# A change to a kernel

A Trainium2 kernel in raw Bass. Each change is traced through the code before it is run; then its result is given, and at the end why.

## The inputs

From the reference program:

~~~python
D_MODEL = 2048
BATCH = 1
SEQ = 256
DEPTH = 1
MIX_WIDTH = D_MODEL
ATTN_WIDTH = MIX_WIDTH // 2
SSM_WIDTH = MIX_WIDTH - ATTN_WIDTH
ATTN_HEAD_DIM = 128
ATTN_HEADS = ATTN_WIDTH // ATTN_HEAD_DIM
MOBA_BLOCK = 256
MOBA_TOPK = 3
Q_CHUNK = 32
SSM_HEAD_DIM = 64
SSM_HEADS = SSM_WIDTH // SSM_HEAD_DIM
SSM_GROUPS = 2
SSM_HEADS_PER_GROUP = SSM_HEADS // SSM_GROUPS
SSM_STATE = 128
SSM_CONV = 4
SSD_CHUNK = 128
XBC_WIDTH = SSM_WIDTH + 2 * SSM_GROUPS * SSM_STATE
IN_COLS = 3 * ATTN_WIDTH + SSM_WIDTH + XBC_WIDTH + SSM_HEADS
SPLIT_POINTS = (ATTN_WIDTH, 2 * ATTN_WIDTH, 3 * ATTN_WIDTH,
                3 * ATTN_WIDTH + SSM_WIDTH, 3 * ATTN_WIDTH + SSM_WIDTH + XBC_WIDTH)
D_FF = 5632
FFN_CONV = 3
EPS = 1e-6
ATTN_WIDTH_2 = D_MODEL // 2
HEAD_DIM_ATTN = 128
N_HEADS_ATTN = ATTN_WIDTH_2 // HEAD_DIM_ATTN
DILATION_PATTERNS = ((128, 1), (512, 4), (2048, 16))
RET_WIDTH = D_MODEL // 2
N_HEADS_RET = 4
RET_V_DIM = RET_WIDTH // N_HEADS_RET
RET_CHUNK = 128
def setup_inputs(seed=0):
    out = dict(first_inputs(seed))
    for name, value in second_inputs(seed + 1).items():
        if name != "x":
            out[name + "_2"] = value
    return out
def setup_inputs(seed=0):
    import zlib
    import numpy as np
    out = dict(_drawn_inputs(seed))
    spreads = {}
    factors = {'norm1_w': 2.876,
     'q_norm_w': 8.0,
     'k_norm_w': 8.0,
     'ssm_conv_b': 3.1,
     'ssm_norm_w': 4.646,
     'norm2_w': 4.511,
     'ffn_conv_b': 4.483,
     'norm_gain_2': 8.0,
     'b_ada_2': 4.977,
     'ret_decay_logit_f_2': 21.984,
     'final_gain_2': 23.03,
     'ret_decay_logit_b_2': 26.032}
    for name, (base, spread) in spreads.items():
        noise = np.random.default_rng([zlib.crc32(name.encode()), seed]).standard_normal(out[name].shape)
        drawn = base * np.exp(spread * noise) if base else spread * noise
        out[name] = __import__('jax').numpy.asarray(drawn.astype(out[name].dtype))
    for name, factor in factors.items():
        out[name] = (out[name] * factor).astype(out[name].dtype)
    return out
~~~

## The kernel

This version passes the check below. Parts that the changes do not touch are left out, as marked.

~~~python
from contextlib import ExitStack
import concourse.bass as bass
from concourse import mybir
F32 = mybir.dt.float32
F32R = mybir.dt.float32r
ALU = mybir.AluOpType
ACT = mybir.ActivationFunctionType
AX_X = mybir.AxisListType.X
P = 128
S = 256
D = 2048
DT = D // P
EPS = 1e-6
SCALE = float(P) ** -0.5
HEADS = 8
SSM_HEADS = 16
FF_TILES = 44
FF_GROUPS = FF_TILES // 4
RET_HEADS = 4
RAW = 8
SPLIT = 4
LEAD = 4
B_IN, B_OUT, B_FF = 0, 11, 15
B_IN2 = B_FF + 3 * FF_GROUPS
B_OUT2 = B_IN2 + 14
BLOCKS = B_OUT2 + 4
G_IN, G_OUT, G_FF = 0, 11, 15
# ... lines 28 to 30 left out
NORMS = (58, 61, 64, 67, 74, 75, 76, 77)
# ... lines 32 to 34 left out
CONVERTED = (80, 81, 82, 83, 87, 91)
OUT_TILES = [8, 9, 10, 11, 12, 13, 14, 15, 0, 1, 2, 3, 4, 5, 6, 7]
OUT_UNITS = ([(0, k) for k in range(5)] + [(1, k) for k in range(5)] + [(0, 5), (1, 5)] + [(0, 6), (0, 7), (1, 6), (1, 7)]
             + [(2, k) for k in range(8)] + [(3, k) for k in range(8)])
def head_tile(low, high, h):
    return low + h if h < 4 else high + h - 4
X_PARTS = ((0, 2), (2, 4), (4, 8), (8, 12), (12, 16))
COLS = dict(norm1=16, norm2=16, ssm_norm=8, q_norm=1, k_norm=1, gain2=16, final=16, b_ada=48,
# ... lines 43 to 47 left out
N_PARAMS = _n
ADA_TILES = 3 * D // P
ADA_STEP = 4
ADA_FIRST = ADA_TILES - ADA_STEP * (FF_GROUPS - 1)
def build(nc, xT, weights, w_dt, w_ada, c_rows, params, const1, const2, rows, outT):
    ctx = ExitStack()
    with ctx:
        at = [(nc.sbuf_base + 127) // 128 * 128]
        def place(name, shape, dtype=F32, offset=None):
            size = 4
            for n in shape[1:]:
                size *= n
            if offset is None:
                offset = at[0]
                at[0] += (size + 31) // 32 * 32
            t = nc.alloc_sbuf_tensor_at(name, shape, dtype, offset=offset)
            return t, offset + (size + 31) // 32 * 32
        def sem(name):
            return ctx.enter_context(nc.semaphore(name))
        X, _ = place("X", [P, DT, S])
        raw, _ = place("raw", [P, RAW, 1024])
        whi, _ = place("whi", [P, SPLIT, 1024], F32R)
        wlo, _ = place("wlo", [P, SPLIT, 1024], F32R)
        at[0] += 192
        gh, _ = place("gh", [P, DT, S], F32R)
        at[0] += 0
        gl, _ = place("gl", [P, DT, S], F32R)
        at[0] += 192
        prm, _ = place("prm", [P, N_PARAMS])
        cst, _ = place("cst", [P, 3 * P + 32])
        rb, _ = place("rb", [P, S])
        small, _ = place("small", [P, 512])
        modT, _ = place("modT", [P, 48])
        ones, ident, tri, ident32 = cst[:, 0:P], cst[:, P:2 * P], cst[:, 2 * P:3 * P], cst[:, 3 * P:]
        ada_at = at[0]
        ada_w, _ = place("ada_w", [P, 2, D])
        c_act, _ = place("c_act", [P, D])
        area = at[0]
        QKVZ, o = place("QKVZ", [P, 32, S], offset=area)
        U, o = place("U", [P, 12, S + 3], offset=o)
        mask, o = place("mask", [P, 3 * P], offset=o)
        conv_acc, _ = place("conv_acc", [P, 4, S], offset=o)
        SB1, o = place("SB1", [P, 2, 2, S], offset=o)
        PTS1, o = place("PTS1", [P, 2, 2, S], offset=o)
        VS1, o = place("VS1", [P, 2, 2, P], offset=o)
        assert o <= nc.sbuf_usable_end, (o, nc.sbuf_usable_end)
        EM, e = place("EM", [P, SSM_HEADS, 3, P], offset=ada_at)
        HSQ, o1 = place("HSQ", [P, 2, 2, S], offset=ada_at)
        HRT, _ = place("HRT", [P, 2, 2, S], offset=o1)
        assert e <= area
        ACUM, _ = place("ACUM", [SSM_HEADS, 3, P], offset=area + 1024 * Q0)
        SQX1, _ = place("SQX1", [P, 2, 4, S], offset=area + 1024 * Q0)
        late = area + 1024 * Q1
        wdt, o = place("wdt", [P, DT, 32], offset=late)
        DTG, o = place("DTG", [P, S], offset=o)
        DTW, o = place("DTW", [P, 6, S + 8], offset=o)
        XD, o = place("XD", [P, 2, D // 2], offset=late)
        CB, o = place("CB", [P, 2, 3, P], offset=o)
        assert o <= area + 1024 * 32
        SQY = [buf[:, :, :, :].rearrange("p a b s -> p (a b) s") for buf in (PTS1, SB1)]
        YB = VS1[:, :, :, :].rearrange("p a b s -> p a (b s)")
        UG, o = place("UG", [P, 4, S + 2], offset=area)
        UV, o = place("UV", [P, 4, S + 2], offset=o)
        CG, o = place("CG", [P, 4, S], offset=o)
# ... lines 112 to 117 left out
        TH, _ = place("TH", [P, 8, S], offset=area)
# ... lines 119 to 126 left out
        SQR = c2[:, 2:4, :, :]
        SQX4, _ = place("SQX4", [P, 2, 4, S], offset=ada_at)
        PS = ctx.enter_context(nc.psum_tensor("PS", [P, 8, 512], F32))
        def col(name, i=0, n=1):
            return prm[:, AT[name] + i:AT[name] + i + n]
        own = PS[:, 4:8, 0:S]
        rcol = small[:, 228:232].rearrange("p (k c) -> p k c", k=2)
        SQUARES, SUMS = (0, 4, 8, 15), (0, 3, 6, 7)
        late_par = ((G_IN2 - 1) % 2, (G_OUT2 + 3) % 2)
        def near_tile(k, t):
            return CG[:, t, :] if k == 2 else SQX4[:, 1, t, :]
        TURNS = (3, 5, 7, 9, 11, 13, 15)
        def spread(k):
            return PS[:, 2 * late_par[k - 2] + 1, 0:S]
        def seen(h, c):
            flat = SB1[:, h % 2, :, :].rearrange("p c d -> p (c d)")
            return flat[:, P:3 * P] if c else flat[:, 0:P]
        def acc_tiles(par):
            return PS[:, 2 * par:2 * par + 2, :].rearrange("p b (t s) -> p (b t) s", t=2)
# ... lines 146 to 151 left out
        s_evac = sem("s_evac")
# ... lines 153 to 161 left out
        s_sp, s_spe, s_spl, s_la = sem("s_sp"), sem("s_spe"), sem("s_spl"), sem("s_la")
        s_nsq, s_nr, s_nrt, s_qk = sem("s_nsq"), sem("s_nr"), sem("s_nrt"), sem("s_qk")
        s_vt, s_sc, s_pt, s_pv = sem("s_vt"), sem("s_sc"), sem("s_pt"), sem("s_pv")
        s_vs, s_exp, s_pts, s_ahi, s_alo = sem("s_vs"), sem("s_exp"), sem("s_pts"), sem("s_ahi"), sem("s_alo")
        s_sb, s_nm, s_pn, s_gated = sem("s_sb"), sem("s_nm"), sem("s_pn"), sem("s_gated")
        s_ac, s_at, s_nb, s_cb, s_cbm = sem("s_ac"), sem("s_at"), sem("s_nb"), sem("s_cb"), sem("s_cbm")
        s_xt, s_xd, s_z = sem("s_xt"), sem("s_xd"), sem("s_z")
        s_r, s_e, s_ex, s_m, s_y, s_yo = sem("s_r"), sem("s_e"), sem("s_ex"), sem("s_m"), sem("s_y"), sem("s_yo")
        s_ysq, s_ysum, s_yrt, s_yn = sem("s_ysq"), sem("s_ysum"), sem("s_yrt"), sem("s_yn")
        s_c, s_adaw = sem("s_c"), [sem("s_adaw0"), sem("s_adaw1")]
        s_ada, s_mt, s_crow = sem("s_ada"), sem("s_mt"), sem("s_crow")
        s_zs = sem("s_zs")
        s_dtr, s_dts, s_or = sem("s_dtr"), sem("s_dts"), sem("s_or")
        s_de, s_dm, s_rvt, s_rvs, s_rsc, s_rm, s_ro = (sem("s_de"), sem("s_dm"), sem("s_rvt"), sem("s_rvs"),
                                                      sem("s_rsc"), sem("s_rm"), sem("s_ro"))
        s_rsq, s_rsum, s_rrt, s_ry, s_rhi = sem("s_rsq"), sem("s_rsum"), sem("s_rrt"), sem("s_ry"), sem("s_rhi")
        s_h, s_fin = sem("s_h"), sem("s_fin")
        s_rows, s_dtg, s_dtc = sem("s_rows"), sem("s_dtg"), sem("s_dtc")
        s_yf, s_rf = sem("s_yf"), sem("s_rf")
        s_zero = sem("s_zero")
        s_tile, s_part = sem("s_tile"), sem("s_part")
        s_fold, s_own, s_near, s_far = sem("s_fold"), sem("s_own"), sem("s_near"), sem("s_far")
        s_rcol, s_icol, s_spread, s_gain = sem("s_rcol"), sem("s_icol"), sem("s_spread"), sem("s_gain")
        s_copy, s_pool = sem("s_copy"), sem("s_pool")
        block = ctx.enter_context(nc.Block())
        @block.sync
        def _(sp):
            for j in range(RAW):
                if j < len(X_PARTS):
                    part = slice(*X_PARTS[j])
                    sp.dma_start(X[:, part, :], xT[:, part, :]).then_inc(s_x[j], 16)
                sp.dma_start(raw[:, j, :], weights[j, :, :]).then_inc(s_raw[j], 16)
            with sp.Fori(1, BLOCKS) as i:
                for j in range(RAW):
                    sp.wait_ge(s_lo, i * RAW + (j + 1 - RAW))
                    sp.dma_start(raw[:, j, :], weights[bass.ds(i * RAW + j, 1), :, :].rearrange("a p n -> (a p) n")
# ... lines 198 to 225 left out
        def _(act):
            links = [0]
            def link(ins):
                links[0] += 1
                ins.then_inc(s_act, 1)
                act.wait_ge(s_act, links[0])
            def split(blk, j):
                blk, j = blk + j // RAW, j % RAW
                act.wait_ge(s_raw[j], blk * 16 + 16)
                act.wait_ge(s_used, blk * RAW + j + 1)
                act.activation(whi[:, j % SPLIT, :], raw[:, j, :], ACT.Copy).then_inc(s_hi, 1)
            def group(blk):
                for j in range(8):
                    split(blk, LEAD + j)
# ... lines 240 to 254 left out
            def gained(t, squared):
                act.wait_ge(s_sq, squared)
                act.activation(X[:, t, :], X[:, t, :], ACT.Copy, scale=col("final", t)).then_inc(s_gain, 1)
            def root(k, n):
                act.wait_ge(s_ss, k + 1)
                act.activation(rb[:, :], PS[:, 4, 0:S], ACT.Sqrt, bias=col("eps"), scale=1.0 / n).then_inc(s_root, 1)
            def column_root(k):
                act.wait_ge(s_ss, k + 1)
                act.activation(rcol[:, k - 2, :], PS[:, 2 * late_par[k - 2], 0:2], ACT.Sqrt, bias=col("eps"),
                               scale=1.0 / D).then_inc(s_rcol, 1)
            def scaled_hi(name, first, end):
                for t in range(first, end):
                    act.activation(gh[:, t, :], X[:, t, :], ACT.Copy, scale=col(name, t)).then_inc(s_gh, 1)
            act.dma_start(prm[:, :], params).then_inc(s_prm, 16)
            act.dma_start(cst[:, :], const1[:, 0:3 * P + 32]).then_inc(s_cst, 16)
            act.wait_ge(s_prm, 16)
            act.activation(small[:, 240:241], col("eps"), ACT.Copy).then_inc(s_warm, 1)
            for u in range(DT // 2):
                for c in range(len(X_PARTS)):
                    if X_PARTS[c][0] == 2 * u:
                        act.wait_ge(s_x[c], 16)
                for t in (2 * u, 2 * u + 1):
                    act.activation(gh[:, t, :], X[:, t, :], ACT.Copy, scale=col("norm1", t)).then_inc(s_gh, 1)
                if u < 4:
                    split(B_IN, u)
# ... lines 280 to 283 left out
            def ssm_base(g, t):
                act.wait_ge(s_evac, G_IN + g + 3)
                if g:
                    act.wait_ge(s_silu, g)
                w = 5 * (4 * g + t)
                act.activation(conv_acc[:, t, :], U[:, 4 * g + t, 3:3 + S], ACT.Identity,
                               bias=col("ssm_conv", w), scale=col("ssm_conv", w + 4)).then_inc(s_base, 1)
            def ssm_silu(g):
                act.wait_ge(s_tap, 12 * (g + 1))
                act.activation(U[:, 4 * g:4 * g + 4, 3:3 + S], conv_acc[:, :, :], ACT.Silu).then_inc(s_silu, 1)
            def gate_silu(buf, at, evac, signal):
                act.wait_ge(s_evac, evac)
                act.activation(buf[:, at:at + 4, :], buf[:, at:at + 4, :], ACT.Silu).then_inc(signal, 1)
            def head_squares(h):
                if h == 0:
                    act.wait_ge(s_ysum, 2)
                if h >= 2:
                    act.wait_ge(s_nr, h - 1)
                act.wait_ge(s_evac, (G_IN + 7 if h < 4 else G_IN + 9) + 2)
                q = head_tile(Q0, Q1, h)
                act.activation(HSQ[:, h % 2, :, :], QKVZ[:, q:q + 5:4, :], ACT.Square).then_inc(s_nsq, 1)
            def head_root(h):
                act.wait_ge(s_nr, h + 1)
                if h >= 2:
                    act.wait_ge(s_qk, 2 * h - 2)
                act.activation(HRT[:, h % 2, :, :], PS[:, 7, :].rearrange("p (c d) -> p c d", c=2), ACT.Sqrt,
                               bias=col("eps"), scale=1.0 / P).then_inc(s_nrt, 1)
            def attention(step, h, layer):
                H = layer * HEADS + h
                SB, PTS, VS = (SB2, PTS2, VS2) if layer else (SB1, PTS1, VS1)
                if step == 4:
                    act.wait_ge(s_vt, H + 1)
                    if H >= 2:
                        act.wait_ge(s_pv, H - 1)
                    act.activation(VS[:, h % 2, :, :], PS[:, 7, 0:S].rearrange("p (c d) -> p c d", c=2),
                                   ACT.Copy).then_inc(s_vs, 1)
                if step == 1:
                    act.wait_ge(s_nm, H + 1)
# ... lines 322 to 326 left out
                if step == 4:
# ... lines 328 to 330 left out
                    if layer:
                        act.activation(PTS[:, h % 2, :, :], PS[:, 5, :].rearrange("p (c d) -> p c d", c=2),
                                       ACT.Copy).then_inc(s_pts, 1)
                    else:
                        act.activation(PTS[:, h % 2, :, :].rearrange("p c d -> p (c d)")[:, 0:3 * P], PS[:, 5, 0:3 * P],
                                       ACT.Copy).then_inc(s_pts, 1)
                if step == 6 and layer == 0:
                    act.wait_ge(s_pv, H + 1)
                    if h < 4:
                        act.activation(QKVZ[:, Q0 + h, :], PS[:, 6, 0:S], ACT.Copy).then_inc(s_ahi, 1)
                    else:
                        act.activation(gh[:, 8 + h, :], PS[:, 6, 0:S], ACT.Copy).then_inc(s_ahi, 1)
                if step == 6 and layer == 1 and h >= 4:
                    act.wait_ge(s_gated, h + 1)
                    act.activation(gh[:, 8 + h, :], QB[:, ZA2 + h, :], ACT.Copy).then_inc(s_ahi, 1)
            def attention_slot(n, b, h0, heads, layer):
                for h in reversed(range(h0, h0 + heads)):
                    step = n - (b + 2 * (h - h0))
                    if 0 <= step < 7:
                        attention(step, h, layer)
            def converted(k, buf, a, b):
                src = a + 2 * k if k < 4 else b + 2 * (k - 4)
                act.activation(gh[:, 2 * k:2 * k + 2, :], buf[:, src:src + 2, :], ACT.Copy).then_inc(s_gh, 1)
            def slot1(n):
                if n < 4:
# ... lines 356 to 371 left out
                if n == 23:
                    act.wait_ge(s_ac, 1)
                    act.activation(ACUM[:, 0:2, :], PS[0:16, 7, S:2 * S].rearrange("p (k l) -> p k l", k=2), ACT.Copy
                                   ).then_inc(s_at, 1)
                    act.activation(ACUM[:, 2, :], PS[0:16, 7, S + P:2 * S], ACT.Copy).then_inc(s_at, 1)
                if n == 78:
                    act.wait_ge(s_crow, 16)
# ... lines 379 to 387 left out
                for g in range(2):
# ... lines 389 to 391 left out
                    if n == 56 + g:
                        act.wait_ge(s_ysum, g + 1)
                        act.activation(YB[:, g, :], PS[:, 6 + g, 0:S], ACT.Sqrt, bias=col("eps"), scale=1.0 / 512
                                       ).then_inc(s_yrt, 1)
                if n in NORMS:
                    head_root(NORMS.index(n))
                if n + 2 in NORMS:
                    head_squares(NORMS.index(n + 2))
# ... lines 400 to 419 left out
            def ffn_base(i, val):
                src, dst = (UV, CV) if val else (UG, CG)
                for t in range(4):
                    k = (i * 4 + t + (FF_TILES if val else 0)) * 4 + AT["ffn_conv"]
                    act.activation(dst[:, t, :], src[:, t, 2:2 + S], ACT.Identity, bias=prm[:, bass.ds(k, 1)],
                                   scale=prm[:, bass.ds(k + 3, 1)]).then_inc(s_fbase, 1)
            def ffn_silu(i):
                act.wait_ge(s_ftap, i * 16 + 8)
                act.activation(CG[:, :, :], CG[:, :, :], ACT.Silu).then_inc(s_fsilu, 1)
            def ffn_hi(i, hi=ah):
                act.wait_ge(s_prod, i + 1)
                act.activation(hi[:, :, :], CG[:, :, :], ACT.Copy).then_inc(s_ah, 1)
            group(B_FF)
            root(1, D)
# ... lines 434 to 484 left out
            def slot2(n):
# ... lines 486 to 498 left out
                for r in range(RET_HEADS):
                    step = n - (RET0 + 2 * r)
                    if step == 0:
# ... lines 502 to 504 left out
                        act.activation(PTS2[:, r % 2, :, :], PS[:, 4, :].rearrange("p (c d) -> p c d", c=2),
                                       ACT.Copy).then_inc(s_rvs, 1)
                    if step == 3:
                        act.wait_ge(s_or, r + 1)
# ... lines 509 to 522 left out
            for n in range(IN2_SLOTS):
                if n >= len(TURNS) - 2:
                    split(B_IN2, LEAD + n)
                if n % 8 == 7:
                    g = n // 8
                    act.wait_ge(s_used, 8 * B_IN2 + n + 1 + SPLIT)
                    act.activation(QB[:, 4 * g:4 * g + 4, :], acc_tiles((G_IN2 + g) % 2), ACT.Copy).then_inc(s_evac, 1)
                slot2(n)
            for s in range(32):
# ... lines 532 to 543 left out
            act.wait_ge(s_spread, 3)
            act.activation(rb[:, :], own[:, 0, :], ACT.Copy).then_inc(s_copy, 1)
        @block.vector
        def _(dve):
            links = [0]
            def link(ins):
                links[0] += 1
                ins.then_inc(s_dve, 1)
                dve.wait_ge(s_dve, links[0])
            def split(blk, j):
                blk, j = blk + j // RAW, j % RAW
                dve.wait_ge(s_hi, blk * RAW + j + 1)
                dve.tensor_tensor(wlo[:, j % SPLIT, :], raw[:, j, :], whi[:, j % SPLIT, :].bitcast(F32),
                                  ALU.subtract).then_inc(s_lo, 1)
            def group(blk):
                for j in range(8):
                    split(blk, LEAD + j)
            def finished(last, grp):
                dve.wait_ge(s_used, last + 1 + SPLIT)
                dve.wait_ge(s_evac, grp + 2)
            def add_to_x(last, grp, par, first):
                finished(last, grp)
                x = X[:, first:first + 4, :]
                dve.tensor_tensor(x, acc_tiles(par), x, ALU.add).then_inc(s_evac, 1)
            def scaled_lo(base, name, first, end):
                for t in range(first, end):
                    dve.wait_ge(s_gh, base + t + 1)
                    dve.scalar_tensor_tensor(gl[:, t, :], X[:, t, :], col(name, t), gh[:, t, :].bitcast(F32),
                                             ALU.mult, ALU.subtract).then_inc(s_gl, 1)
            def sum_chunk(k, c, buf):
                dve.wait_ge(s_sq, SQUARES[k] + c + 1)
                if c > 1:
                    dve.wait_ge(s_sum, SUMS[k] + c - 1)
                dve.tensor_tensor(buf[:, 0, :, :], buf[:, 0, :, :], buf[:, 1, :, :], ALU.add).then_inc(s_sum, 1)
            def fold(k, c, buf):
                dve.wait_ge(s_sum, SUMS[k] + c)
                link(dve.tensor_tensor(buf[:, 0, 0:2, :], buf[:, 0, 0:2, :], buf[:, 0, 2:4, :], ALU.add))
                dve.tensor_tensor(buf[:, 0, 0, :], buf[:, 0, 0, :], buf[:, 0, 1, :], ALU.add).then_inc(s_fold, 1)
            def near(k, t, buf, count):
                dve.wait_ge(s_sq, SQUARES[k] + 4 + t)
                dve.wait_ge(s_near, count)
                dve.wait_ge(s_fold, k + 1)
                dve.tensor_tensor(buf[:, 0, 0, :], buf[:, 0, 0, :], near_tile(k, t), ALU.add).then_inc(s_near, 1)
            def column_inverse(k):
                dve.wait_ge(s_rcol, k - 1)
                dve.reciprocal(rcol[:, k - 2, :], rcol[:, k - 2, :]).then_inc(s_icol, 1)
                dve.wait_ge(s_spread, k - 1)
            def inverse_root(k):
                dve.wait_ge(s_root, k + 1)
                dve.reciprocal(rb[:, :], rb[:, :]).then_inc(s_rb, 1)
# ... lines 594 to 596 left out
            for u in range(DT // 2):
                for t in (2 * u, 2 * u + 1):
                    dve.wait_ge(s_gh, t + 1)
                    dve.scalar_tensor_tensor(gl[:, t, :], X[:, t, :], col("norm1", t), gh[:, t, :].bitcast(F32),
                                             ALU.mult, ALU.subtract).then_inc(s_gl, 1)
                if u < 4:
                    split(B_IN, u)
            dve.memset(U[:, :, 0:3], 0.0).then_inc(s_ready, 1)
            def ssm_evac(g):
                finished(8 * (B_IN + g) + 7, G_IN + g)
                dve.wait_ge(s_rb, 1)
                dve.tensor_tensor(U[:, 4 * g:4 * g + 4, 3:3 + S], acc_tiles((G_IN + g) % 2),
                                  rb[:, :].unsqueeze(1).to_broadcast([P, 4, S]), ALU.mult).then_inc(s_evac, 1)
            def ssm_taps(g, t):
                w = 5 * (4 * g + t)
                dve.wait_ge(s_base, 4 * g + t + 1)
                for k in range(3):
                    if k:
                        dve.wait_ge(s_tap, 12 * g + 3 * t + k)
                    dve.scalar_tensor_tensor(conv_acc[:, t, :], U[:, 4 * g + t, 2 - k:2 - k + S],
                                             col("ssm_conv", w + 3 - k), conv_acc[:, t, :], ALU.mult, ALU.add
                                             ).then_inc(s_tap, 1)
            def land(g):
                finished(8 * (B_IN + g) + 7, G_IN + g)
                dve.tensor_tensor(QKVZ[:, 4 * (g - 3):4 * (g - 3) + 4, :], acc_tiles((G_IN + g) % 2),
                                  rb[:, :].unsqueeze(1).to_broadcast([P, 4, S]), ALU.mult).then_inc(s_evac, 1)
            W = [DTW[:, k, :] for k in range(6)]
            def dt_steps(n):
# ... lines 625 to 648 left out
                if n == 17:
                    link(dve.tensor_tensor(W[4], W[4], W[2], ALU.mult))
                    link(dve.scalar_tensor_tensor(small[:, 248:256], W[0][:, S:], 0.0, W[4][:, S:], ALU.min, ALU.subtract))
                    link(dve.scalar_tensor_tensor(W[1][:, 0:S], W[0][:, 0:S], 0.0, W[4][:, 0:S], ALU.max, ALU.add))
                if n == 18:
# ... lines 654 to 659 left out
            NB = small[:, 176:224].rearrange("p (k h) -> p k h", k=3)
            def bias_steps():
                dve.wait_ge(s_ac, 1)
                dve.wait_ge(s_at, 1)
                dve.tensor_scalar(NB[:, 0, :], PS[:, 7, 0:16], -1.0, None, ALU.mult)
                link(dve.tensor_scalar(NB[:, 2, :], PS[:, 7, 16:32], -1.0, None, ALU.mult))
                dve.tensor_tensor(NB[:, 1, :], PS[:, 7, 32:48], NB[:, 0, :], ALU.add).then_inc(s_nb, 1)
            def spread_x(j):
                dve.wait_ge(s_xt, j + 1)
                if j == 0:
                    dve.wait_ge(s_dts, 2)
                for c in range(2):
                    dve.tensor_tensor(XD[:, c, P * j:P * j + P].rearrange("p (h d) -> p h d", h=2),
                                      PS[:, 4 + j % 2, P * c:P * c + P].rearrange("p (h d) -> p h d", h=2),
                                      small[:, 16 + 16 * c + 2 * j:18 + 16 * c + 2 * j].unsqueeze(2).to_broadcast([P, 2, 64]),
                                      ALU.mult).then_inc(s_xd, 1)
            def masked(g):
                dve.wait_ge(s_cb, g + 1)
                cb = PS[:, 6 + g, 0:3 * P].rearrange("p (k l) -> p k l", k=3)
                dve.tensor_tensor(CB[:, g, 0:3:2, :], cb[:, 0:3:2, :], tri.unsqueeze(1).to_broadcast([P, 2, P]), ALU.mult
                                  ).then_inc(s_cbm, 1)
                dve.tensor_copy(CB[:, g, 1, :], cb[:, 1, :]).then_inc(s_cbm, 1)
            def decay(h):
                if h == 0:
                    dve.wait_ge(s_r, 16)
                    dve.wait_ge(s_nb, 1)
                for k in range(3):
                    dve.tensor_scalar(EM[:, h, k, :], EM[:, h, k, :], NB[:, k, h:h + 1], 0.0, ALU.add, ALU.min
                                      ).then_inc(s_e, 1)
            def weigh(j):
                dve.wait_ge(s_ex, j + 1)
                if j == 0:
                    dve.wait_ge(s_cbm, 4)
                pair = EM[:, 2 * j:2 * j + 2, :, :]
                dve.tensor_tensor(pair, pair, CB[:, j // 4, :, :].unsqueeze(1).to_broadcast([P, 2, 3, P]), ALU.mult
                                  ).then_inc(s_m, 1)
            def ssm_out(j):
                dve.wait_ge(s_y, j + 1)
                dve.wait_ge(s_z, 1 + j // 4)
                if j >= 2:
                    dve.wait_ge(s_yo, 2 * j - 2)
                dve.scalar_tensor_tensor(YB[:, j % 2, :], U[:, j, 3:3 + S], col("d_skip", j), PS[:, 6 + j % 2, 0:S],
                                         ALU.mult, ALU.add).then_inc(s_yo, 1)
                dve.wait_ge(s_yo, 2 * j + 1)
                dve.tensor_tensor(QKVZ[:, Z + j, :], YB[:, j % 2, :], QKVZ[:, Z + j, :], ALU.mult).then_inc(s_yo, 1)
            def ssm_norm(g):
                dve.wait_ge(s_yrt, g + 1)
                link(dve.reciprocal(YB[:, g, :], YB[:, g, :]))
                for t in range(4):
                    y = QKVZ[:, Z + 4 * g + t, :]
                    dve.scalar_tensor_tensor(y, y, col("ssm_norm", 4 * g + t), YB[:, g, :], ALU.mult, ALU.mult
                                             ).then_inc(s_yn, 1)
            def head_norm(h):
                dve.wait_ge(s_nrt, h + 1)
                link(dve.reciprocal(HRT[:, h % 2, :, :], HRT[:, h % 2, :, :]))
                for k in range(2):
                    t = QKVZ[:, head_tile(Q0, Q1, h) + 4 * k, :]
                    dve.scalar_tensor_tensor(t, t, col("k_norm" if k else "q_norm"), HRT[:, h % 2, k, :],
                                             ALU.mult, ALU.mult).then_inc(s_qk, 1)
            def attention(step, h, layer):
                H = layer * HEADS + h
                SB = SB2 if layer else SB1
                if step == 0:
                    if layer:
                        if h >= 2:
                            dve.wait_ge(s_pt, H - 1)
                        link(dve.scalar_tensor_tensor(SB[:, h % 2, :, :], c2[:, 0, :, :], -2.0 ** -(h + 1),
                                                      c2[:, 1, :, :], ALU.mult, ALU.add))
# ... lines 728 to 750 left out
                if step == 6 and layer:
# ... lines 752 to 754 left out
                    if h >= 4:
                        dve.wait_ge(s_gated, h + 1)
                        dve.wait_ge(s_ahi, H - 3)
                        dve.tensor_tensor(gl[:, 8 + h, :], z, gh[:, 8 + h, :].bitcast(F32), ALU.subtract).then_inc(s_gl, 1)
                if step == 6 and not layer and h >= 4:
                    dve.wait_ge(s_ahi, h + 1)
                    dve.tensor_tensor(gl[:, 8 + h, :], PS[:, 6, 0:S], gh[:, 8 + h, :].bitcast(F32),
                                      ALU.subtract).then_inc(s_gl, 1)
            def attention_slot(n, b, h0, heads, layer):
                for h in reversed(range(h0, h0 + heads)):
                    step = n - (b + 2 * (h - h0))
                    if 0 <= step < 7:
                        attention(step, h, layer)
            def converted(k, before, buf, a, b):
                src = a + 2 * k if k < 4 else b + 2 * (k - 4)
                dve.wait_ge(s_gh, before + k + 1)
                dve.tensor_tensor(gl[:, 2 * k:2 * k + 2, :], buf[:, src:src + 2, :], gh[:, 2 * k:2 * k + 2, :].bitcast(F32),
                                  ALU.subtract).then_inc(s_gl, 1)
            def slot1(n):
                if 1 <= n < 4:
# ... lines 775 to 794 left out
                if n in (32, 33):
                    masked(n - 32)
                if 34 <= n < 34 + SSM_HEADS:
                    decay(n - 34)
                if 35 <= n < 35 + SSM_HEADS and n % 2:
                    weigh((n - 35) // 2)
                if 38 <= n < 54 and n % 2 == 0:
                    ssm_out((n - 38) // 2)
                if n in (54, 55):
                    dve.wait_ge(s_ysq, n - 53)
                    y = SQY[n - 54]
                    link(dve.tensor_tensor(y[:, 0:2, :], y[:, 0:2, :], y[:, 2:4, :], ALU.add))
                    dve.tensor_tensor(y[:, 0, :], y[:, 0, :], y[:, 1, :], ALU.add).then_inc(s_yf, 1)
                if n in (57, 58):
                    ssm_norm(n - 57)
                if n - 1 in NORMS:
                    head_norm(NORMS.index(n - 1))
                if n in CONVERTED:
                    converted(CONVERTED.index(n), DT, QKVZ, Z, Q0)
                attention_slot(n, ATT0, 0, 8, 0)
            def ada_first(k):
                if k == 0:
                    dve.wait_ge(s_c, 1)
                dve.wait_ge(s_adaw[k % 2], 16 * (k // 2 + 1))
                w = ada_w[:, k % 2, :]
                dve.scalar_tensor_tensor(w, w, 1.0, c_act[:, :], ALU.mult, ALU.mult, accum_out=modT[:, k:k + 1]
                                         ).then_inc(s_ada, 1)
            for n in range(IN_SLOTS):
                split(B_IN, LEAD + n)
                if n == 64:
                    dve.wait_ge(s_mask, 16)
# ... lines 826 to 831 left out
            for s in range(32):
# ... lines 833 to 836 left out
                if s in (13, 15, 23, 31):
                    c = (13, 15, 23, 31).index(s)
                    add_to_x(8 * B_OUT + s, G_OUT + c, (G_OUT + c) % 2, 4 * c)
                    if 0 < c < 3:
# ... lines 841 to 846 left out
            def ffn_evac(last, grp, par, dst):
                finished(last, grp)
                dve.tensor_tensor(dst[:, :, 2:2 + S], acc_tiles(par), rb[:, :].unsqueeze(1).to_broadcast([P, 4, S]),
                                  ALU.mult).then_inc(s_evac, 1)
            def ffn_taps(i, val, t):
                src, dst = (UV, CV) if val else (UG, CG)
                k = (i * 4 + t + (FF_TILES if val else 0)) * 4 + AT["ffn_conv"]
                n = 4 if val else 0
                dve.wait_ge(s_fbase, i * 8 + (n + t + 1))
                dve.scalar_tensor_tensor(dst[:, t, :], src[:, t, 1:1 + S], prm[:, bass.ds(k + 2, 1)], dst[:, t, :],
                                         ALU.mult, ALU.add).then_inc(s_ftap, 1)
                dve.wait_ge(s_ftap, i * 16 + (2 * (n + t) + 1))
                dve.scalar_tensor_tensor(dst[:, t, :], src[:, t, 0:S], prm[:, bass.ds(k + 1, 1)], dst[:, t, :],
                                         ALU.mult, ALU.add).then_inc(s_ftap, 1)
            def ffn_product(i):
                dve.wait_ge(s_fsilu, i + 1)
                dve.wait_ge(s_ftap, i * 16 + 16)
                dve.tensor_tensor(CG[:, :, :], CG[:, :, :], CV[:, :, :], ALU.mult).then_inc(s_prod, 1)
            def ffn_lo(i, hi=ah, lo=al):
                dve.wait_ge(s_ah, i + 1)
                dve.tensor_tensor(lo[:, :, :], CG[:, :, :], hi[:, :, :].bitcast(F32), ALU.subtract).then_inc(s_al, 1)
            for j in range(8):
                split(B_FF, LEAD + j)
# ... lines 870 to 878 left out
            for j in range(8):
                split(B_FF + 1, LEAD + j)
                if 2 <= j < 6:
                    ffn_taps(0, False, j - 2)
                if j in (0, 6):
                    ada_first(6 + j // 6)
            ffn_evac(8 * B_FF + 15, G_FF + 1, (G_FF + 1) % 2, UV)
            first, last = 1, FF_GROUPS - 1
            def ada_tile(i, k):
                dve.wait_ge(s_adaw[k % 2], i * (16 * ADA_STEP // 2) + 16 * ((ADA_FIRST - ADA_STEP + k) // 2 + 1))
                w = ada_w[:, k % 2, :]
                dve.scalar_tensor_tensor(w, w, 1.0, c_act[:, :], ALU.mult, ALU.mult,
                                         accum_out=modT[:, bass.ds(i * ADA_STEP + (ADA_FIRST - ADA_STEP + k), 1)]
                                         ).then_inc(s_ada, 1)
# ... lines 893 to 934 left out
            def last_add(t):
                if t < 3:
                    dve.wait_ge(s_own, t + 1)
                else:
                    finished(8 * B_IN2 - 1, G_IN2 - 1)
                dve.tensor_tensor(X[:, 12 + t, :], own[:, t, :], X[:, 12 + t, :], ALU.add).then_inc(s_tile, 1)
# ... lines 941 to 963 left out
            for t in range(DT + 1):
# ... lines 965 to 969 left out
                if t:
                    k = t - 1
                    dve.wait_ge(s_gh, 2 * DT + 6 + k + 1)
                    dve.scalar_tensor_tensor(gl[:, k, :], TH[:, k % 8, :], modT[:, k:k + 1], gh[:, k, :].bitcast(F32),
                                             ALU.add, ALU.subtract).then_inc(s_gl, 1)
                    if k in TURNS:
                        split(B_IN2 - 1, LEAD + 6 + TURNS.index(k))
            def decays(r):
                dve.wait_ge(s_de, 2 * r + 2)
                if r == 0:
                    dve.wait_ge(s_c2, 16)
                for k in range(2):
                    dve.tensor_tensor(E12[:, k, :, :], E12[:, k, :, :], c2[:, 4 + k, :, :], ALU.mult).then_inc(s_dve, 1)
                links[0] += 2
                dve.wait_ge(s_dve, links[0])
                dve.tensor_tensor(DM[:, r, :, :], E12[:, 0, :, :], E12[:, 1, :, :], ALU.add).then_inc(s_dm, 1)
            def decayed(r):
                dve.wait_ge(s_rsc, r + 1)
                if r >= 2:
                    dve.wait_ge(s_ro, r - 1)
                if r == 0:
                    dve.wait_ge(s_dm, RET_HEADS)
                dve.scalar_tensor_tensor(SB2[:, r % 2, :, :], PS[:, 5, :].rearrange("p (c d) -> p c d", c=2),
                                         SCALE, DM[:, r, :, :], ALU.mult, ALU.mult).then_inc(s_rm, 1)
            def retained(r):
                dve.wait_ge(s_ro, r + 1)
                dve.tensor_copy(QB[:, VR2 + 2 * r:VR2 + 2 * r + 2, :], PS[:, 6, :].rearrange("p (c d) -> p c d", c=2)
                                ).then_inc(s_or, 1)
            def gated(r):
                dve.wait_ge(s_rrt, r + 1)
                link(dve.reciprocal(VS2[:, r % 2, :, :], VS2[:, r % 2, :, :]))
                inv = VS2[:, r % 2, :, :].rearrange("p c d -> p (c d)").unsqueeze(1).to_broadcast([P, 2, S])
                z = QB[:, ZR2 + 2 * r:ZR2 + 2 * r + 2, :]
                dve.wait_ge(s_zs, 4)
                dve.tensor_tensor(z, QB[:, VR2 + 2 * r:VR2 + 2 * r + 2, :], z, ALU.mult).then_inc(s_ry, 1)
                dve.wait_ge(s_ry, 2 * r + 1)
                dve.tensor_tensor(z, z, inv, ALU.mult).then_inc(s_ry, 1)
# ... lines 1007 to 1065 left out
        def _(pe):
            def product(b, out, tiles, first, last, hi, lo, apart=False, ready=None):
                for half in range(2):
                    kt = tiles[half]
# ... lines 1070 to 1080 left out
            def group(unit, j0, units, grp, par, hi, lo, need):
                pe.wait_ge(s_evac, grp + 1)
                for u in range(units):
                    pe.wait_ge(s_lo, unit + (u + 1))
                    if need is not None:
                        pe.wait_ge(s_gl, need(2 * u + 1))
                    product((j0 + u) % SPLIT, acc_tiles(par), (2 * u, 2 * u + 1), u == 0, u == units - 1, hi, lo)
# ... lines 1088 to 1122 left out
            def whole(blk, grp, par, need):
                group(blk * 8, 0, 8, grp, par, gh, gl, need)
            def stream_in(blk, grp, n, need):
                g, u = n // 8, n % 8
                if u == 0:
                    pe.wait_ge(s_evac, grp + g + 1)
                pe.wait_ge(s_lo, 8 * blk + n + 1)
                product(n % SPLIT, acc_tiles((grp + g) % 2), (2 * u, 2 * u + 1), u == 0, u == 7, gh, gl,
                        ready=need if g == 0 else None)
            def stream_out(blk, grp, s, base, last=False):
                g, u = OUT_UNITS[s]
                if u == 0:
                    pe.wait_ge(s_evac, grp + g + 1)
                pe.wait_ge(s_lo, 8 * blk + s + 1)
                pe.wait_ge(s_gl, base + (1 + u if u < 6 else 2 * u - 4))
                product(s % SPLIT, own if last else acc_tiles((grp + g) % 2), (2 * u, 2 * u + 1), u == 0,
                        u == 7 and not last, gh, gl, apart=last)
            def sum_squares(k, buf):
                pe.wait_ge(s_fold, k + 1)
                if k:
                    pe.wait_ge(s_root, k)
                pe.matmul(PS[:, 4, 0:S], ones, buf[:, 0, 0, :], start=True, stop=True).then_inc(s_ss, 1)
            pe.wait_ge(s_zero, 1)
            for _ in range(13):
                pe.matmul(PS[:, 7, 0:S], VS1[:, 0, 0, :], VS1[:, 0, :, :], start=True, stop=True)
            pe.sem_inc(s_used, SPLIT)
            def attention(step, h, layer):
                H = layer * HEADS + h
                SB, PTS, VS = (SB2, PTS2, VS2) if layer else (SB1, PTS1, VS1)
# ... lines 1152 to 1166 left out
                if step == 4:
# ... lines 1168 to 1170 left out
                    else:
                        pe.wait_ge(s_evac, (G_IN + 10 if h < 4 else G_OUT) + 2)
                        pe.wait_ge(s_nrt, sum(m < ATT0 + 4 + 2 * h for m in NORMS))
                    if H >= 1:
                        pe.wait_ge(s_vs, H)
# ... lines 1176 to 1181 left out
                    for c in range(2):
                        for b in range(2 if layer else c + 1):
                            src = SB[:, h % 2, c, P * b:P * b + P] if layer else seen(h, c)[:, P * b:P * b + P]
                            at = S * b + (P * c if layer or not b else 0)
                            mm = pe.transpose(PS[:, 5, at:at + P], src, ident)
                    mm.then_inc(s_pt, 1)
                if step == 6:
# ... lines 1189 to 1201 left out
            def attention_slot(n, b, h0, heads, layer):
                for h in reversed(range(h0, h0 + heads)):
                    step = n - (b + 2 * (h - h0))
                    if 0 <= step < 7:
                        attention(step, h, layer)
            def slot1(n):
# ... lines 1208 to 1227 left out
                if n == 23:
                    pe.wait_ge(s_dts, 2)
                    for c in range(2):
                        pe.matmul(PS[:, 7, 16 * c:16 * c + 16], tri, LA[:, c, :], start=True, stop=True)
                    pe.matmul(PS[:, 7, 32:48], ones, LA[:, 0, :], start=True, stop=True)
                    for c in range(2):
                        mm = pe.matmul(PS[0:16, 7, S + P * c:S + P * c + P], LA[:, c, :], tri, start=True, stop=True)
# ... lines 1235 to 1256 left out
                        pe.wait_ge(s_yo, 2 * (j - 2) + 1)
                    for c in range(2):
                        for q in (2 * j, 2 * j + 1):
                            lo = 64 * (q % 2)
                            out = PS[lo:lo + 64, 6 + j % 2, P * c:S]
                            em = EM[:, q, 0:2, :] if c == 0 else EM[:, q, 2, :]
                            mm = pe.matmul(out, XD[:, c, 64 * q:64 * q + 64], em, start=(c == 0), stop=(c == 1),
                                           skip_group_check=True)
                    mm.then_inc(s_y, 1)
                if n in (56, 57):
                    g = n - 56
                    pe.wait_ge(s_yf, g + 1)
                    pe.matmul(PS[:, 6 + g, 0:S], ones, SQY[g][:, 0, :], start=True, stop=True).then_inc(s_ysum, 1)
                if n in NORMS:
                    h = NORMS.index(n)
                    pe.wait_ge(s_nsq, h + 1)
                    if h:
                        pe.wait_ge(s_nrt, h)
                    else:
                        pe.wait_ge(s_yrt, 2)
                    done = sum(ATT0 + 4 + 2 * v < n for v in range(HEADS))
                    if done:
                        pe.wait_ge(s_vs, done)
                    pe.matmul(PS[:, 7, :], ones, HSQ[:, h % 2, :, :], start=True, stop=True).then_inc(s_nr, 1)
                attention_slot(n, ATT0, 0, 8, 0)
            W1, W3 = DTW[:, 1, :], DTW[:, 3, :]
            LA = small[:, 88:120].rearrange("p (c h) -> p c h", c=2)
            for n in range(IN_SLOTS):
                stream_in(B_IN, G_IN, n, lambda kt: kt + 1)
                slot1(n)
            for s in range(32):
                stream_out(B_OUT, G_OUT, s, DT)
                slot1(IN_SLOTS + s)
            need_ff = lambda kt: DT + 10 + kt + 1
            whole(B_FF, G_FF, G_FF % 2, need_ff)
            sum_squares(1, SQX2)
            whole(B_FF + 1, G_FF + 1, (G_FF + 1) % 2, need_ff)
            def down(i, unit, grp, hi=ah, lo=al):
                pe.wait_ge(s_al, i + 1)
                for d in range(4 if hi is ah else 3):
                    group(unit + 2 * d, 2 * d, 2, grp + d, (G_FF + d) % 2, hi, lo, None)
# ... lines 1298 to 1304 left out
            def slot2(n):
                for r in reversed(range(RET_HEADS)):
# ... lines 1307 to 1331 left out
                    if step == 6:
                        pe.wait_ge(s_rf, r + 1)
                        if r:
                            pe.wait_ge(s_rrt, r)
                        pe.matmul(PS[:, 7, 0:S], ones, SQR[:, r % 2, 0, :], start=True, stop=True).then_inc(s_rsum, 1)
                attention_slot(n, ATT2, 0, 4, 1)
                attention_slot(n, ATT3, 4, 4, 1)
# ... lines 1339 to 1342 left out
            for s in range(30):
                stream_out(B_OUT2, G_OUT2, s, before + DT, last=OUT_UNITS[s][0] == 3)
                slot2(IN2_SLOTS + s)
            last_pair(2, range(12, 16), False, 8 * B_OUT2 + 30, gh, gl)
            column_squares(3, SQX4)
def _units(w):
    k, n = w.shape
    return w.reshape(k // 256, 2, P, n // 512, 512).transpose(3, 0, 2, 1, 4).reshape(n // 512, k // 256, P, 1024)
def _out_units(w):
    u = _units(w)
    return [u[g, OUT_TILES[2 * k] // 2][None] for g, k in OUT_UNITS]
def _cols(v):
    return v.reshape(-1, P).T
def kernel(**inputs):
# ... lines 1357 to 1377 left out
    def rows(v):
        return np.broadcast_to(v.reshape(1, -1), (P, v.size))
# ... lines 1380 to 1404 left out
    for name, v in dict(xT=xT, weights=weights, w_dt=w_dt, w_ada=w_ada, c_rows=c_rows, params=params, const1=const1,
                        const2=const2).items():
        arrays[name] = np.ascontiguousarray(v)
        args.append(nc.dram_tensor(name, v.shape, mybir.dt.from_np(arrays[name].dtype), kind="ExternalInput").ap())
    outT = nc.dram_tensor("outT", (P, DT, S), F32, kind="ExternalOutput").ap()
    rows = nc.dram_tensor("rows", (SSM_HEADS, 3 * P), F32, kind="Internal").ap()
# ... lines 1411 to 1415 left out
~~~

## The check

Each version is built for the chip and then run in the instruction-level simulator with its race detector on. The run must end, and the outputs must be finite and agree with the reference within bounds. A version can fail by a data race, a semaphore race, a deadlock, NaN or inf, wrong values, a read of memory that it has not written, or a refusal by the build. The simulator fills memory that was never written with NaN and refuses most reads of bytes that still belong to an earlier tile.

## Change 1, to the kernel above

~~~diff
--- before.py
+++ after.py
@@ -78,6 +78,8 @@
         rb, _ = place("rb", [P, S])
         small, _ = place("small", [P, 512])
         modT, _ = place("modT", [P, 48])
+        at[0] = (at[0] + 255) // 256 * 256
+        ones_r, _ = place("ones_r", [P, P], F32R)
         ones, ident, tri, ident32 = cst[:, 0:P], cst[:, P:2 * P], cst[:, 2 * P:3 * P], cst[:, 3 * P:]
         ada_at = at[0]
         ada_w, _ = place("ada_w", [P, 2, D])
@@ -93,7 +95,9 @@
         assert o <= nc.sbuf_usable_end, (o, nc.sbuf_usable_end)
         EM, e = place("EM", [P, SSM_HEADS, 3, P], offset=ada_at)
         HSQ, o1 = place("HSQ", [P, 2, 2, S], offset=ada_at)
-        HRT, _ = place("HRT", [P, 2, 2, S], offset=o1)
+        HRT, o1 = place("HRT", [P, 2, 2, S], offset=o1)
+        HSH, o1 = place("HSH", [P, 2, 2, S], F32R, offset=o1)
+        HSL, o1 = place("HSL", [P, 2, 2, S], F32R, offset=o1)
         assert e <= area
         ACUM, _ = place("ACUM", [SSM_HEADS, 3, P], offset=area + 1024 * Q0)
         SQX1, _ = place("SQX1", [P, 2, 4, S], offset=area + 1024 * Q0)
@@ -179,6 +183,7 @@
         s_rows, s_dtg, s_dtc = sem("s_rows"), sem("s_dtg"), sem("s_dtc")
         s_yf, s_rf = sem("s_yf"), sem("s_rf")
         s_zero = sem("s_zero")
+        s_one, s_nhi, s_nlo = sem("s_one"), sem("s_nhi"), sem("s_nlo")
         s_tile, s_part = sem("s_tile"), sem("s_part")
         s_fold, s_own, s_near, s_far = sem("s_fold"), sem("s_own"), sem("s_near"), sem("s_far")
         s_rcol, s_icol, s_spread, s_gain = sem("s_rcol"), sem("s_icol"), sem("s_spread"), sem("s_gain")
@@ -301,7 +306,13 @@
                     act.wait_ge(s_nr, h - 1)
                 act.wait_ge(s_evac, (G_IN + 7 if h < 4 else G_IN + 9) + 2)
                 q = head_tile(Q0, Q1, h)
+                if h == 0:
+                    act.activation(ones_r[:, :], ones, ACT.Copy).then_inc(s_one, 1)
+                if h >= 2:
+                    act.wait_ge(s_nlo, h - 1)
                 act.activation(HSQ[:, h % 2, :, :], QKVZ[:, q:q + 5:4, :], ACT.Square).then_inc(s_nsq, 1)
+                act.wait_ge(s_nsq, h + 1)
+                act.activation(HSH[:, h % 2, :, :], HSQ[:, h % 2, :, :], ACT.Copy).then_inc(s_nhi, 1)
             def head_root(h):
                 act.wait_ge(s_nr, h + 1)
                 if h >= 2:
@@ -709,6 +720,10 @@
                     y = QKVZ[:, Z + 4 * g + t, :]
                     dve.scalar_tensor_tensor(y, y, col("ssm_norm", 4 * g + t), YB[:, g, :], ALU.mult, ALU.mult
                                              ).then_inc(s_yn, 1)
+            def head_low(h):
+                dve.wait_ge(s_nhi, h + 1)
+                dve.tensor_tensor(HSL[:, h % 2, :, :], HSQ[:, h % 2, :, :], HSH[:, h % 2, :, :].bitcast(F32), ALU.subtract
+                                  ).then_inc(s_nlo, 1)
             def head_norm(h):
                 dve.wait_ge(s_nrt, h + 1)
                 link(dve.reciprocal(HRT[:, h % 2, :, :], HRT[:, h % 2, :, :]))
@@ -807,6 +822,8 @@
                     dve.tensor_tensor(y[:, 0, :], y[:, 0, :], y[:, 1, :], ALU.add).then_inc(s_yf, 1)
                 if n in (57, 58):
                     ssm_norm(n - 57)
+                if n + 1 in NORMS:
+                    head_low(NORMS.index(n + 1))
                 if n - 1 in NORMS:
                     head_norm(NORMS.index(n - 1))
                 if n in CONVERTED:
@@ -1269,7 +1286,7 @@
                     pe.matmul(PS[:, 6 + g, 0:S], ones, SQY[g][:, 0, :], start=True, stop=True).then_inc(s_ysum, 1)
                 if n in NORMS:
                     h = NORMS.index(n)
-                    pe.wait_ge(s_nsq, h + 1)
+                    pe.wait_ge(s_nlo, h + 1)
                     if h:
                         pe.wait_ge(s_nrt, h)
                     else:
@@ -1277,7 +1294,10 @@
                     done = sum(ATT0 + 4 + 2 * v < n for v in range(HEADS))
                     if done:
                         pe.wait_ge(s_vs, done)
-                    pe.matmul(PS[:, 7, :], ones, HSQ[:, h % 2, :, :], start=True, stop=True).then_inc(s_nr, 1)
+                    if h == 0:
+                        pe.wait_ge(s_one, 1)
+                    pe.matmul(PS[:, 7, :], ones_r[:, :], HSH[:, h % 2, :, :], start=True, stop=False)
+                    pe.matmul(PS[:, 7, :], ones_r[:, :], HSL[:, h % 2, :, :], start=False, stop=True).then_inc(s_nr, 1)
                 attention_slot(n, ATT0, 0, 8, 0)
             W1, W3 = DTW[:, 1, :], DTW[:, 3, :]
             LA = small[:, 88:120].rearrange("p (c h) -> p c h", c=2)
~~~

### Trace

1. The hunks, in order.
   - `at[0]` is rounded up to 256 and `ones_r` [128,128] F32R (512 bytes a partition) is placed before `ada_at`, so `ada_at`, `area` and everything behind them move.
   - `HSH` and `HSL` ([P,2,2,256] F32R, 4096 bytes each) are placed after `HRT`.
   - New semaphores: `s_one`, `s_nhi`, `s_nlo`.
   - ACT `head_squares` gains the copy into `ones_r`, a wait on `s_nlo`, a wait on its own `s_nsq`, and a copy HSQ to HSH.
   - DVE gains `head_low`, writing HSL = HSQ − HSH.
   - DVE `slot1` calls it at `n + 1 in NORMS`.
   - PE waits `s_nlo` instead of `s_nsq`.
   - The single fp32 matmul into bank 7 becomes an F32R pair, start/no stop then no start/stop.

2. Space. The printed sizes up to `modT`, without `prm`, are 16384 + 32768 + 16384 + 16384 + 192 + 16384 + 16384 + 192 + 1664 + 1024 + 2048 + 192 = 120000. Then come 24576 for `ada_w` and `c_act`, 32768 for QKVZ, 12448 for U, 1536 for mask, and 4096 + 4096 + 2048, giving 201568. `prm` is partly unseen, but its printed uses (122 columns of the first `COLS` line, 60 for `ssm_conv`, 352 for `ffn_conv`) make it a little over 2 KiB. About 204000 plus the base stands against roughly 212992 by the Trainium skill's SBUF page. Growth is at most 512 + 224 bytes. The second layer's placements are left out, so their own limits cannot be formed.

3. Overlays at `ada_at`. HSQ takes bytes 0–4095, HRT 4096–8191, HSH 8192–12287 and HSL 12288–16383. EM covers 0–24575, `ada_w[:, 0]` 0–8191, `ada_w[:, 1]` 8192–16383, and `c_act` 16384–24575. The new buffers therefore fall on EM and on the second `ada_w` slot, which HSQ and HRT did not touch.

4. Is EM finished when HSH is first written? `head_squares(0)` has `act.wait_ge(s_ysum, 2)`. That follows `s_yf`, which follows the squares of the gated outputs, which follow `dve.wait_ge(s_y, j + 1)` for j = 7, the last matmul reading EM. HSL follows `s_nhi`, so it lies behind the same wait.

5. Does a DMA into `ada_w[:, 1]` arrive while HSH or HSL is live? Its issuing lines are left out (198 to 225 or another unseen stretch). The old overlay already required the first slot to wait for the last read of HRT in `head_norm(7)`, DVE slot 78. Any wait of that strength, shared by both slots, would also cover the PE's read of HSL, since `s_nr` 8 leads to `s_nrt` 8 and then to `s_qk`. Whether slot 1 shares it cannot be read here. This stays an open risk without a finding.

6. ones_r: who has filled `ones` when ACT reads it? The load is `act.dma_start(cst[:, :], ...)` with `s_cst`; no printed ACT wait names it. However `act.wait_ge(s_ysum, 2)` comes before the copy, and those two increments are PE matmuls that read `ones` themselves, so PE must already be behind the load. The read is ordered through `s_ysum`. PE reads `ones_r` first at h = 0, behind `pe.wait_ge(s_one, 1)`, and nothing printed writes it again.

7. The trips on ACT, DVE and PE. `NORMS` = 58, 61, 64, 67, 74, 75, 76, 77. Squares run on ACT at slots 56, 59, 62, 65, 72, 73, 74, 75. `head_low` runs on DVE at 57, 60, 63, 66, 73, 74, 75, 76. The matmuls run on PE at 58 and so on, roots on ACT at the same slots, `head_norm` on DVE one later.

8. First trip, deadlock question. DVE slot 57 waits `s_nhi` 1 from ACT slot 56, which waits `s_ysum` 2 from PE slot 57, which waits `s_yf` 2 from DVE slot 55. PE slot 57 streams unit 57, needing `s_lo` 58, from DVE's slot-53 split. `head_squares(0)` also needs `s_evac` 9. Could that increment sit later in DVE than `head_low(0)`? DVE's own `split(B_IN, LEAD + 57)` at the head of slot 57 needs `s_hi` 62. With the slot-by-slot ACT splits (their loop is not printed), that lies after ACT slot 56. The old program already needed that order, so the new wait adds no cycle.

9. Crowded trips. ACT slot 74 runs `head_root(4)` (`s_nr` 5), then `head_squares(6)`, which waits `s_nr` 5 and `s_nlo` 5. The latter is `head_low(4)` on DVE slot 73, fed by ACT slot 72. ACT slot 75 waits `s_nr` 6: PE slot 75 waits `s_nlo` 6 from DVE slot 74, fed by ACT slot 73. DVE slot 75 does `head_low(6)` (ACT 74), then `head_norm(4)` (`s_nrt` 5, ACT 74). DVE slot 76 does `head_low(7)`, needing `s_nhi` 8 from ACT 75, then `head_norm(5)`, needing `s_nrt` 6, also ACT 75. `head_root(7)` at ACT 77 needs `s_qk` 12, given by `head_norm(5)` at DVE 76. Every arrow goes backwards.

10. Does DVE stall on attention before `head_low`? `attention_slot` is the last call in a DVE slot, so slot N−1's low part precedes that slot's attention. The printed step 6 waits `s_ahi`, whose ACT copy needs `s_pv` from PE in that same slot N−2. PE reaches that slot before its slot-N matmul. The other steps are partly left out.

11. Reuse of buffers. At h = 2, ACT waits `s_nr` 1 and `s_nlo` 1 before rewriting HSQ[0] and HSH[0]. `s_nr` sits on the second matmul, and the TensorE page says matmuls complete in program order, so both reads are over. DVE rewrites HSL[0] only after `s_nhi` 3, which ACT issues after that same `s_nr` wait. ACT reads HSQ back only after `act.wait_ge(s_nsq, h + 1)`: 1, 2, ..., 8. Each new semaphore has one incrementing engine.

12. Bank 7. The pair writes all 512 columns. The first has `start=True`, the second adds, and nothing stands between them on PE. The waits guarding against ACT's readers (`s_nrt` h, `s_vs`, `s_yrt` 2) precede the first matmul, and with that `start=True` and the adding second matmul the PSUM page's accumulation rule is satisfied.

13. Operands and values. Both matmul operands are F32R, 128 by 128 against 128 by 512. HSH is written by an ACT copy and HSL by a DVE subtraction, the same producers as `whi` and `wlo`. Ones survive rounding exactly, and hi plus lo restores the square to well within a norm's needs. DVE's inputs both start at partition 0.

14. Weighing. The printed chains close without a cycle or stale read. The riskiest new access is the HSH/HSL overlay on `ada_w[:, 1]`, whose refill wait is unseen. On the compute side the buffer reuse is closed by `act.wait_ge(s_nr, h - 1)`. A data race would be the first failure if that refill were released early. A pass is the forecast.

Verdict before the run: it passes the check (chance of passing: 77 in 100).

### Result

The version passed the check. It also gave the right result on a Trainium2 chip.

## Why change 1 passed

A near version failed with a data race:

~~~text
RaceCondition: Single-core race (core 0)
WRITE(ones_r_74) without proper synchronization with prior op WRITE(c_act_61) that updates s_crow to 16, but this WRITE only waited on s_crow >= 0. The prior op is SDMA packets on SWDGE queue 0 (qPoolDynamic) engines 0,1,2,3,4,5,6,7,8,9,10,11,12,13,14,15 (#2 on engine 0).
Prior Instruction I-216 :  PL DMACopy wait:S[s_yo]>=16 out=[dt.float32@c_act_61_set:[[2048, 128], [1, 2048]]] in=[dt.float32@c_rows_set:[[2048, 128], [1, 2048]]] queue=qPoolDynamic mode=Copy oob_is_err=True cce_op=AluOpType.bypass single_packet=False ant_dge_precooked=False  update:S[s_crow]+=16
[cut]
~~~

From that version to this one:

~~~diff
--- before.py
+++ after.py
@@ -79,4 +79,6 @@
         small, _ = place("small", [P, 512])
         modT, _ = place("modT", [P, 48])
+        at[0] = (at[0] + 255) // 256 * 256
+        ones_r, _ = place("ones_r", [P, P], F32R)
         ones, ident, tri, ident32 = cst[:, 0:P], cst[:, P:2 * P], cst[:, 2 * P:3 * P], cst[:, 3 * P:]
         ada_at = at[0]
@@ -97,5 +99,4 @@
         HSH, o1 = place("HSH", [P, 2, 2, S], F32R, offset=o1)
         HSL, o1 = place("HSL", [P, 2, 2, S], F32R, offset=o1)
-        ones_r, o1 = place("ones_r", [P, P], F32R, offset=o1)
         assert e <= area
         ACUM, _ = place("ACUM", [SSM_HEADS, 3, P], offset=area + 1024 * Q0)
~~~

The place most likely to break was where `ones_r` lives. In the near version it was placed right after `HSL` with `offset=o1`. From `ada_at`, HSQ, HRT, HSH and HSL take 4 × 4096 = 16384 bytes, exactly the size of `ada_w` (2 × 2048 × 4), so `ones_r` fell on the first 512 bytes of `c_act` in each partition. The message names that pair: the DMA that fills `c_act` from `c_rows`, waiting only `S[s_yo]>=16`, and the write of `ones_r`, which waited on `s_crow >= 0`, that is, not at all. Sixteen `s_yo` increments mean that `ssm_out` has ended; the DMA may then run while `head_squares(0)` copies `ones` into `ones_r`.

In this version `ones_r, _ = place("ones_r", [P, P], F32R)` stands before `ada_at = at[0]`, so it has bytes of its own and no printed overlay shares them. HSL ends exactly where `c_act` begins, so the `c_act` load touches neither HSH nor HSL. The deciding rule comes from the message: a write must be ordered after an earlier DMA write to the same bytes, for instance by waiting on that DMA's semaphore. The refill of `ada_w[:, 1]` is issued in lines left out; the pass shows no race there.

The trace in hindsight. The forecast was right. Step 3 held the deciding numbers: HSL at 12288–16383 and `c_act` at 16384–24575, with `ones_r` outside through step 1's "before `ada_at`". The trace never drew the conclusion that this placement keeps `ones_r` off `c_act`; it gave the HSH/HSL overlay on `ada_w[:, 1]` as the riskiest access. Step 5's doubt about that refill rested on left-out lines and is settled by the pass, as are the partly unseen attention steps in step 10 and the space total in step 2.

To carry over. When a new buffer is chained behind others in an overlaid region, add up the byte offsets to see which older tensor it lands on, and check that its reads and writes are ordered against those of that tensor, the DMA that fills that tensor included.
